# A change to a kernel

A Trainium2 kernel in Tile. Each change is traced through the code before it is run; then its result is given, and at the end why.

## The inputs

From the reference program:

~~~python
D_MODEL = 1024
BATCH = 1
SEQ = 1024
DEPTH = 1
N_HEADS = 8
HEAD_DIM = 64
ATTN_WIDTH = N_HEADS * HEAD_DIM
N_IDX_HEADS = 8
IDX_DIM = 64
TOPK_MAX = 256
Q_BLOCK = 128
CONV_CH = 512
CONV_KERNEL = 31
D_FF = -(-8 * D_MODEL // (3 * 256)) * 256
PLE_DIM = 256
EPS = 1e-6
IN_SIZES = (ATTN_WIDTH, ATTN_WIDTH, ATTN_WIDTH, N_IDX_HEADS * IDX_DIM, IDX_DIM,
            N_IDX_HEADS, 2 * CONV_CH, D_MODEL, D_MODEL)
IN_WIDTH = sum(IN_SIZES)
kernel_name = "hybrid_dsa_conformer_gated_block"
_first_inputs = setup_inputs
_narrow_inputs = setup_inputs
~~~

The reference program's inputs, by name, type and shape:

~~~text
x: float32 [1, 1024, 1024]
p: float32 [1, 1, 1024, 256]
g_mix: float32 [1, 1024]
w_in: float32 [1, 1024, 5192]
g_q: float32 [1, 64]
g_k: float32 [1, 64]
conv_w: float32 [1, 31, 1, 512]
conv_b: float32 [1, 512]
conv_ln_g: float32 [1, 512]
conv_ln_b: float32 [1, 512]
w_attn_o: float32 [1, 512, 1024]
w_conv_o: float32 [1, 512, 1024]
w_out: float32 [1, 1024, 1024]
g_ffn: float32 [1, 1024]
w_ffn_gate: float32 [1, 1024, 2816]
w_ffn_up: float32 [1, 1024, 2816]
w_ffn_down: float32 [1, 2816, 1024]
g_ple: float32 [1, 1024]
w_ple_gate: float32 [1, 1024, 1024]
w_ple_proj: float32 [1, 256, 1024]
~~~

## The kernel

This version passes the check below.

~~~python
from contextlib import ExitStack
import numpy as np
import concourse.bacc as bacc
import concourse.bass as bass
import concourse.tile as tile
from concourse import mybir
from concourse._compat import with_exitstack
from concourse.bass_utils import run_bass_kernel_spmd
from concourse.masks import make_identity
F32 = mybir.dt.float32
FR = mybir.dt.float32r
BF16 = mybir.dt.bfloat16
F16 = mybir.dt.float16
I32 = mybir.dt.int32
AF = mybir.ActivationFunctionType
ALU = mybir.AluOpType
PSUM = bass.MemoryType.PSUM
DRAM = bass.MemoryType.DRAM
P = 128
S = 1024
D = 1024
H = 512
NH = 8
HD = 64
CC = 512
TAPS = 31
TOPK = 256
EPS = 1e-6
BIG = 3.0e38
NEG = -1.0e30
MASKED = 1.5e38
PSCALE = 4096.0
UNITS = 39
WBUFS = 3
RAWS = 2
SQ_N = (2, 2, 2, 2, 0, 0, 0, 0)
IX1 = (0, 0, 1, 1, 1, 1, 1, 1)
IXT = (0, 2, 2, 2, 2, 2, 3, 3)
MIX = 'iic' * 12
T_C, C_C = (2, 2, 2), (4, 4, 4)
T_G, G_C = 2, (4,) * 16
T_K, K_C = 3, (4, 4, 4, 4)
V_C, V_NORM = (5, 5, 50, 50), (0, 0, 0, 1)
FILL = (2, 2, 2, 2, 2, 1, 1, 1)
FIRST = (0, 1)
PAIRS = tuple(range(2, 22, 2))
CHUNKS = ((0, 1, 2, 3), (4, 5, 6, 7), (8, 9, 10, 11), (12, 13, 14, 15), (20, 21), (16, 17, 18, 19))
DOWN = [0, 4, 8, 12, 16, 18]
V_MIX, V_FFN, V_PLE = 0, 8, 16
V_GQ, V_GK = 24, 25
V_CB, V_LG, V_LB = 26, 30, 34
V_CW = 38
V_N = 38 + 4 * TAPS
@with_exitstack
def tile_layer(ctx: ExitStack, tc: tile.TileContext, A, out):
    nc = tc.nc
    pe, dve, act, pool, sp = nc.tensor, nc.vector, nc.scalar, nc.gpsimd, nc.sync
    cp = ctx.enter_context(tc.tile_pool(name="const", bufs=1))
    up = ctx.enter_context(tc.tile_pool(name="units", bufs=UNITS))
    gp = ctx.enter_context(tc.tile_pool(name="psg", bufs=2, space=PSUM))
    mp = ctx.enter_context(tc.tile_pool(name="psm", bufs=3, space=PSUM))
    fp = ctx.enter_context(tc.tile_pool(name="psf", bufs=1, space=PSUM))
    dp = ctx.enter_context(tc.tile_pool(name="spill", bufs=1, space=DRAM))
    cnt = [0]
    def nm(s):
        cnt[0] += 1
        return f"{s}_{cnt[0]}"
    def U(name="u", dt=F32, shape=(P, S)):
        return up.tile(list(shape), dt, tag="u", name=nm(name))
    def UW(tag, dt=FR):
        return up.tile([P, S], dt, tag=tag, name=nm(tag), bufs=RAWS if tag == "raw" else WBUFS)
    def C(shape, dt=F32, name="c"):
        n = nm(name)
        return cp.tile(list(shape), dt, tag=n, name=n)
    def PG():
        return gp.tile([P, S], F32, tag="g", name=nm("g"))
    def PM(shape=(P, 512)):
        return mp.tile(list(shape), F32, tag="m", name=nm("m"))
    vecs = C((P, V_N), name="vecs")
    ident = C((P, P), name="ident")
    make_identity(nc, ident)
    ones = C((P, 1), name="ones")
    pool.memset(ones, 1.0)
    mhalf = C((P, 16), name="mhalf")
    pool.memset(mhalf, -0.5)
    headsel = C((P, 2), name="headsel")
    pool.memset(headsel, 0.0)
    for u in range(2):
        pool.memset(headsel[64 * u:64 * u + 64, u:u + 1], 1.0)
    def pump(gen, k=1):
        for _ in range(k):
            next(gen, None)
    def chain(*gens):
        for g in gens:
            yield from g
    def mv(dst, src):
        sp.dma_start(dst.bitcast(F32), src.bitcast(F32))
    def vec(c):
        return vecs[:, c:c + 1]
    def load_w(src):
        n = src.shape[-1]
        raw = UW("raw", F32)[:, :n]
        sp.dma_start(raw, src)
        return raw
    def split_w(raw, lo_eng, keep):
        n = raw.shape[-1]
        hi, lo = (U("wk", FR), U("wk", FR)) if keep else (UW("whi")[:, :n], UW("wlo")[:, :n])
        act.activation(hi, raw, AF.Copy)
        lo_eng.tensor_tensor(lo, raw, hi.bitcast(F32), op=ALU.subtract)
        return hi, lo
    HV = [slice(0, 512), slice(512, 1024)]
    plan, loaded, made = [], [], []
    def want(name, i=None, eng=None, keep=False):
        plan.append((name, i, eng or dve, keep))
    def load(n):
        while len(loaded) < min(n, len(plan)):
            n_, i_ = plan[len(loaded)][:2]
            loaded.append(load_w(A[n_] if i_ is None else A[n_][i_]))
    def stage(n):
        while len(made) < min(n, len(plan)):
            load(len(made) + 1)
            made.append(split_w(loaded[len(made)], *plan[len(made)][2:]))
    def weights(name, i=None, ahead=2):
        at_ = weights.at
        assert plan[at_][:2] == (name, i), (plan[at_], name, i)
        stage(at_ + ahead)
        load(at_ + ahead + 1)
        weights.at += 1
        t = made[at_]
        made[at_] = None
        return t
    weights.at = 0
    def split_x(hi, lo, x, lo_eng=None):
        act.activation(hi, x, AF.Copy)
        (lo_eng or dve).tensor_tensor(lo, x, hi.bitcast(F32), op=ALU.subtract)
    def gemm(groups, W, X, k0=0, k1=None, fill=None, per=()):
        K = len(W)
        for k in range(k0, K if k1 is None else k1):
            if fill is not None:
                pump(fill, per[k])
            for t, (wi, xi) in enumerate(((0, 0), (0, 1), (1, 0))):
                for ps, sl in groups:
                    pe.matmul(ps, lhsT=W[k][wi], rhs=X[k][xi][:, sl],
                              start=(k == 0 and t == 0), stop=(k == K - 1 and t == 2))
    def halves(ps):
        return [(ps[:, 0:512], slice(0, 512)), (ps[:, 512:1024], slice(512, 1024))]
    def wk(wt, K, off=0, width=P, stride=P):
        return [(wt[0][:, off + k * stride: off + k * stride + width],
                 wt[1][:, off + k * stride: off + k * stride + width]) for k in range(K)]
    def rstd_of(sumsq_ps, scale, width):
        ms = up.tile([P, 16], F32, tag="s64", name=nm("ms"), bufs=4)[:, :width]
        dve.tensor_scalar(ms, sumsq_ps, scale, EPS, op0=ALU.mult, op1=ALU.add)
        r = up.tile([P, 16], F32, tag="s64", name=nm("r"), bufs=4)[:, :width]
        pool.tensor_tensor(r, ms, mhalf[:, :width], op=ALU.pow)
        return r
    def colsum(x, tbs):
        ps = PM()
        for i, tb in enumerate(tbs):
            pe.matmul(ps[:, i:i + 1], lhsT=x[:, tb * P:(tb + 1) * P], rhs=ones,
                      start=True, stop=True)
        return ps[:, :len(tbs)]
    def replicate(r, n):
        reps = []
        for h in range(0, n, 4):
            ps = PM()
            for i in range(4):
                pe.transpose(ps[:, i * P:(i + 1) * P], r[:, h + i:h + i + 1].to_broadcast([P, P]), ident)
            reps.append(ps)
        return reps
    def accum_sq(ss, x, sl):
        sq = U("sq")
        act.activation(sq[:, sl], x[:, sl], AF.Square)
        if ss[0] is None:
            ss[0] = sq
        else:
            dve.tensor_tensor(ss[0][:, sl], ss[0][:, sl], sq[:, sl], op=ALU.add)
    def rms_stats(acc, hs):
        tbs = list(range(hs[0] * 4, hs[-1] * 4 + 4))
        return rstd_of(colsum(acc, tbs), 1.0 / D, len(tbs))
    def rms_apply(xs, gcol, hs, HI, LO, r):
        sl = slice(hs[0] * 512, hs[-1] * 512 + 512)
        rep = replicate(r, 4 * len(hs))
        h, prev = None, None
        for k in range(len(xs) + 1):
            if k < len(xs):
                h = U("h")
                for r_, hf in zip(rep, hs):
                    s_ = HV[hf]
                    dve.scalar_tensor_tensor(h[:, s_], xs[k][:, s_], vec(gcol + k), r_, op0=ALU.mult, op1=ALU.mult)
            if prev is not None:
                split_x(HI[k - 1][:, sl], LO[k - 1][:, sl], prev[:, sl], pool if k % 2 else dve)
            prev = h
            yield
    for i in range(2):
        want("w_pp", i)
    want("w_kiwi")
    for i in range(4):
        want("w_qi", i)
    for i in range(4):
        want("w_ca", i)
        want("w_cg", i)
    for n in range(8):
        want("w_ga", n)
        want("w_gc", n)
    for name in ("w_k", "w_v", "w_q", "w_co", "w_ao"):
        for i in range(4):
            want(name, i, pool if name in ("w_co", "w_ao") else dve)
    for i in range(16):
        want("w_out", i % 8, dve)
    for f in FIRST:
        want("w_fg", f, dve, f != FIRST[0])
        want("w_fu", f, dve, f != FIRST[0])
    xs = []
    spill_pw = []
    hhi = [U("hhi", FR) for _ in range(8)]
    hlo = [U("hlo", FR) for _ in range(8)]
    hT = list(zip(hhi, hlo))
    gqk = C((P, 1), name="gqk")
    wi = C((P, 8, 8), name="wi")
    ppw = []
    def x_loads(n):
        for _ in range(n):
            t = U("x")
            sp.dma_start(t, A["xT"][len(xs)])
            xs.append(t)
    def pw_block(n, pT, then):
        ps = PG()
        wt = wk(ppw[n // 4], 2, off=(n % 4) * 256)
        if n:
            gemm(halves(ps), wt, pT)
        else:
            for h in halves(ps):
                gemm([h], wt, pT)
        then()
        o = U("pw")
        if n in (1, 3):
            dve.tensor_copy(o, ps)
        else:
            act.activation(o, ps, AF.Copy)
        d = dp.tile([P, S], F32, tag=f"pw{n}", name=nm("pw"))
        sp.dma_start(d, o)
        spill_pw.append(d)
    def start():
        pin = [[U("p")[:, 0:512] for _ in range(2)] for _ in HV]
        ws = [slice(0, 256), slice(256, 1024)]
        raws = [U("pw"), UW("raw", F32)]
        for i in range(2):
            sp.dma_start(pin[i][0], A["pT"][0][:, HV[i]])
            sp.dma_start(raws[i][:, ws[i]], A["w_pp"][0][:, ws[i]])
            sp.dma_start(pin[i][1], A["pT"][1][:, HV[i]])
        loaded.append(None)
        x_loads(4)
        load(2)
        x_loads(4)
        sp.dma_start(vecs, A["vecs"])
        load(3)
        whi, wlo = UW("whi"), UW("wlo")
        made.append((whi, wlo))
        pT = [(U("phi", FR), U("plo", FR)) for _ in range(2)]
        for i, sl in enumerate(HV):
            split_x(whi[:, ws[i]], wlo[:, ws[i]], raws[i][:, ws[i]])
            for k in range(2):
                split_x(pT[k][0][:, sl], pT[k][1][:, sl], pin[i][k], pool if i else dve)
        ppw.append(weights("w_pp", 0, 1))
        acc = [None]
        sqs = list(xs)
        def between(n):
            if n == 2:
                stage(2)
            for _ in range(SQ_N[n]):
                accum_sq(acc, sqs.pop(0), slice(0, S))
        for n in range(8):
            if n == 4:
                ppw.append(weights("w_pp", 1, 1))
            pw_block(n, pT, lambda: between(n))
            if n == 4:
                r0 = rms_stats(acc[0], (0, 1))
                dve.tensor_tensor(gqk, vec(V_GQ), vec(V_GK), op=ALU.mult)
            if n == 5:
                stage(3)
                load(4)
            if n == 7:
                stage(4)
                load(5)
            if n == 5:
                ap_ = rms_apply(xs, V_MIX, (0, 1), hhi, hlo, r0)
            if n >= 5:
                pump(ap_)
        return ap_
    kih = U("kih", FR)
    kil = U("kil", FR)
    wiT = U("wiT")
    def first_blocks(ap_):
        wt = weights("w_kiwi")
        ps = PG()
        gk = [(ps[0:72, HV[0]], HV[0]), (ps[0:72, HV[1]], HV[1])]
        wk_ = wk(wt, 8, width=72, stride=72)
        wq = weights("w_qi", 0, 1)
        pq = PG().rearrange("p (a b) -> p a b", a=2)
        for k in range(8):
            if k == 5:
                stage(5)
                load(6)
            pump(ap_, 1 if k < 7 else 9)
            if k < 5:
                gemm(gk, wk_, hT, k, k + 1)
                gemm(qi_groups(pq), wk(wq, 8), hT, k, k + 1)
        gemm(gk, wk_, hT, 5)
        act.activation(kih[0:64], ps[0:64], AF.Copy)
        dve.tensor_tensor(kil[0:64], ps[0:64], kih[0:64].bitcast(F32), op=ALU.subtract)
        mv(kih[64:128], kih[0:64])
        mv(kil[64:128], kil[0:64])
        dve.tensor_copy(wiT[0:8], ps[64:72])
        gemm(qi_groups(pq), wk(wq, 8), hT, 5)
        qi_out(0, pq)
    def qi_groups(ps):
        return [(ps[:, 0, 0:384], slice(256, 640)), (ps[:, 1, 0:384], slice(640, 1024))]
    def qi_out(j, ps):
        hi, lo = U("qih", FR), U("qil", FR)
        hv = hi[:, 0:768].rearrange("p (a b) -> p a b", a=2)
        lv = lo[:, 0:768].rearrange("p (a b) -> p a b", a=2)
        act.activation(hv, ps[:, :, 0:384], AF.Copy)
        dve.tensor_tensor(lv, ps[:, :, 0:384], hv.bitcast(F32), op=ALU.subtract)
        for u in range(2):
            q = qis[2 * j + u]
            rows = slice(64 * u, 64 * u + 64)
            mv(q[0:64, 0:768], hi[rows, 0:768])
            mv(q[64:128, 0:768], lo[rows, 0:768])
    keep = C((P, P), name="keep")
    pool.memset(keep, MASKED)
    pool.affine_select(out=keep, in_=keep, pattern=[[-1, P]], compare_op=ALU.is_ge,
                       fill=-MASKED, base=0, channel_multiplier=1)
    bias = {b: C((P, P * (b + 1)), BF16, name="bias") for b in range(8)}
    for b in range(2):
        pool.memset(bias[b], 0.0)
        blk = bias[b][:, P * b: P * b + P]
        pool.affine_select(out=blk, in_=blk, pattern=[[-1, P]], compare_op=ALU.is_ge,
                           fill=NEG, base=0, channel_multiplier=1)
    YB = list(range(2, 8))
    yt = {}
    for bs in ((7,), (6,), (5,), (4, 2), (3,)):
        t = U("Y")
        at_ = 0
        for b in bs:
            yt[b] = t[:, at_:at_ + P * (b + 1)]
            at_ += P * (b + 1)
    def ysl(b):
        return yt[b]
    def spans(n):
        n = max(n, 256)
        return (1, n) if n <= 512 else (2, n // 2)
    def view(ps, n):
        a, w = spans(n)
        return ps.rearrange("p (a b) -> p a b", a=2)[:, 0:a, 0:w]
    def idx_head(b, h):
        n = P * (b + 1)
        a, w = spans(n)
        for i in range(a):
            ks = slice(i * w, (i + 1) * w)
            ps = PM()[:, :w]
            for t, kk in enumerate((kih, kil)):
                pe.matmul(ps, lhsT=qis[h][:, P * b - 256: P * b - 128], rhs=kk[:, ks], start=(t == 0), stop=(t == 1))
            y = ysl(b)[:, ks]
            rel = U("rel")[:, :w]
            act.activation(rel, ps, AF.Relu, scale=HD ** -0.5)
            if h == 0:
                dve.tensor_scalar(y, rel, wi[:, b, 0:1], None, op0=ALU.mult)
            else:
                dve.scalar_tensor_tensor(y, rel, wi[:, b, h:h + 1], y, op0=ALU.mult, op1=ALU.add)
        if h == NH - 1:
            d = ysl(b)[:, P * b:]
            dve.tensor_tensor(d, d, keep, op=ALU.min)
    def idx_scores(bs, hs):
        for h in hs:
            for b in bs:
                idx_head(b, h)
                yield
    ix1 = [idx_scores((7, 6, 5), (2 * j, 2 * j + 1)) for j in range(4)]
    ix2 = idx_scores((4, 3, 2), range(NH))
    qis = [U("qis", FR) for _ in range(NH)]
    def qi_block(j):
        wt = weights("w_qi", j)
        ps = PG().rearrange("p (a b) -> p a b", a=2)
        gemm(qi_groups(ps), wk(wt, 8), hT, fill=ix1[j - 2] if j > 1 else None, per=IX1)
        if j == 1:
            pw = PM()
            for tb in range(8):
                pe.transpose(pw[:, tb * 8:tb * 8 + 8], wiT[0:8, tb * P:(tb + 1) * P], ident[0:8, 0:8])
            dve.tensor_scalar(wi.rearrange("p a b -> p (a b)"), pw[:, 0:64], float(NH) ** -0.5, None, op0=ALU.mult)
        qi_out(j, ps)
    junk = C((P, S), BF16, name="junk")
    junka = C((P, S), BF16, name="junka")
    equal = C((P, S), BF16, name="equal")
    EXPS = (126, 63, 32, 16, 8, 4, 2, 1)
    class Search:
        def __init__(self, YB, on_act):
            self.YB, self.on_act, nb = YB, on_act, len(YB)
            self.cn, self.sg, self.kk, self.lim, self.tr, self.d, self.base = (
                C((P, nb), name=n) for n in ("cn", "sg", "kk", "lim", "tr", "d", "base"))
            pool.memset(self.tr, 2.0 ** -126)
        def signs(self, i):
            b, c = self.YB[i], slice(i, i + 1)
            y, n = ysl(b), P * (b + 1)
            dve.tensor_scalar(junk[:, :n], y, 0.0, 0.0, op0=ALU.is_ge, op1=ALU.add, accum_out=self.cn[:, c])
            dve.tensor_scalar(self.d[:, c], self.cn[:, c], float(TOPK), None, op0=ALU.is_ge)
            dve.tensor_scalar(self.sg[:, c], self.d[:, c], 2.0, -1.0, op0=ALU.mult, op1=ALU.add)
            dve.tensor_scalar(y, y, self.sg[:, c], None, op0=ALU.mult)
            dve.tensor_scalar(self.kk[:, c], self.d[:, c], float(n - 2 * TOPK + 1), float(TOPK),
                              op0=ALU.mult, op1=ALU.add)
            two, less = (2.0, float(-2 - n)) if self.on_act else (1.0, -1.0)
            dve.tensor_scalar(self.lim[:, c], self.kk[:, c], two, less, op0=ALU.mult, op1=ALU.add)
        def count(self):
            for i, b in enumerate(self.YB):
                n, c = P * (b + 1), slice(i, i + 1)
                if self.on_act:
                    act.activation(junka[:, :n], ysl(b), AF.Sign, scale=-1.0, bias=self.tr[:, c],
                                   accum_out=self.cn[:, c])
                else:
                    dve.tensor_scalar(junk[:, :n], ysl(b), self.tr[:, c], 0.0, op0=ALU.is_lt, op1=ALU.add,
                                      accum_out=self.cn[:, c])
            dve.tensor_tensor(self.d, self.cn, self.lim, op=ALU.is_le)
        def step(self, i):
            self.count()
            if i == 0:
                dve.tensor_tensor(self.tr, self.tr, self.d, op=ALU.mult)
                dve.tensor_scalar(self.tr, self.tr, 2.0 ** EXPS[0], None, op0=ALU.mult)
            elif i <= 8:
                this, nxt = EXPS[i - 1], EXPS[i] if i < 8 else 0
                yes, no = 2.0 ** nxt, 2.0 ** (nxt - this)
                dve.tensor_scalar(self.d, self.d, yes - no, no, op0=ALU.mult, op1=ALU.add)
                dve.tensor_tensor(self.tr, self.tr, self.d, op=ALU.mult)
                if i == 8:
                    dve.tensor_copy(self.base, self.tr)
                    dve.tensor_scalar(self.tr, self.tr, 1.5, None, op0=ALU.mult)
            else:
                dve.scalar_tensor_tensor(self.d, self.d, -1.0 if i == 31 else -0.5, self.base, op0=ALU.add, op1=ALU.mult)
                dve.scalar_tensor_tensor(self.tr, self.d, 2.0 ** (8 - i), self.tr, op0=ALU.mult, op1=ALU.add)
        def settle(self):
            if self.on_act:
                for i, b in enumerate(self.YB):
                    n, c = P * (b + 1), slice(i, i + 1)
                    dve.tensor_scalar(junk[:, :n], ysl(b), self.tr[:, c], 0.0, op0=ALU.is_le, op1=ALU.add,
                                      accum_out=self.cn[:, c])
                dve.tensor_tensor(self.d, self.cn, self.kk, op=ALU.is_lt)
                dve.scalar_tensor_tensor(self.d, self.d, 0.75 * 2.0 ** -23, self.tr, op0=ALU.mult, op1=ALU.mult)
                dve.tensor_tensor(self.tr, self.tr, self.d, op=ALU.add)
            dve.tensor_tensor(self.tr, self.tr, self.sg, op=ALU.mult)
        def mask(self, i):
            b, c = self.YB[i], slice(i, i + 1)
            n = P * (b + 1)
            dve.tensor_scalar(ysl(b), ysl(b), self.sg[:, c], None, op0=ALU.mult)
            eq = equal[:, :n]
            dve.tensor_scalar(junk[:, :n], ysl(b), self.tr[:, c], 0.0, op0=ALU.is_gt, op1=ALU.add, accum_out=self.cn[:, c])
            dve.tensor_scalar(self.kk[:, c], self.cn[:, c], -1.0, float(TOPK), op0=ALU.mult, op1=ALU.add)
            dve.tensor_scalar(eq, ysl(b), self.tr[:, c], None, op0=ALU.is_equal)
            pre = junk.bitcast(F16)[:, :n]
            dve.tensor_tensor_scan(pre, eq, eq, 0.0, op0=ALU.add, op1=ALU.bypass)
            dve.scalar_tensor_tensor(eq, pre, self.kk[:, c], eq, op0=ALU.is_le, op1=ALU.mult)
            dve.scalar_tensor_tensor(eq, ysl(b), self.tr[:, c], eq, op0=ALU.is_gt, op1=ALU.add)
            dve.tensor_scalar(bias[b], eq, -1.0, -NEG, op0=ALU.add, op1=ALU.mult)
    def search(bs, on_act):
        s = Search(bs, on_act)
        for i in range(len(bs)):
            s.signs(i)
        yield
        for i in range(32):
            s.step(i)
            yield
        s.settle()
        for i in range(len(bs)):
            s.mask(i)
            yield
    glu = []
    cain = {}
    def conv_a(j, fill=None, per=()):
        wa = weights("w_ca", j)
        ps = PG()
        gemm(halves(ps), wk(wa, 8), hT, fill=fill, per=per)
        a = U("ca")
        act.activation(a, ps, AF.Copy)
        cain[j] = a
    def conv_g(j, fill=None, per=()):
        wg = weights("w_cg", j)
        ps = PG()
        gemm(halves(ps), wk(wg, 8), hT, fill=fill, per=per)
        s = U("cs")
        act.activation(s, ps, AF.Sigmoid)
        g = U("glu")
        pool.tensor_tensor(g, cain.pop(j), s, op=ALU.mult)
        glu.append(g)
    cacc = {}
    def tap(j, i):
        sh = TAPS - 1 - i
        return glu[j][:, :S - sh], slice(sh, S), vec(V_CW + j * TAPS + i)
    def conv_taps(j, taps):
        acc = U("cacc")
        cacc[j] = acc
        act.activation(acc, glu[j], AF.Identity, scale=tap(j, TAPS - 1)[2], bias=vec(V_CB + j))
        for i in taps:
            g, sl, w = tap(j, i)
            dve.scalar_tensor_tensor(acc[:, sl], g, w, acc[:, sl], op0=ALU.mult, op1=ALU.add)
            yield
    def conv_norm():
        ys = [cacc[j] for j in range(4)]
        t1, t2 = U("t1"), U("t2")
        dve.tensor_tensor(t1, ys[0], ys[1], op=ALU.add)
        dve.tensor_tensor(t2, ys[2], ys[3], op=ALU.add)
        dve.tensor_tensor(t1, t1, t2, op=ALU.add)
        yield
        cs = colsum(t1, range(8))
        mu = up.tile([P, 16], F32, tag="s64", name=nm("mu"), bufs=4)[:, :8]
        dve.tensor_scalar(mu, cs, 1.0 / CC, None, op0=ALU.mult)
        yield
        rep = replicate(mu, 8)
        acc = [None]
        for j in range(4):
            for sl, r_ in zip(HV, rep):
                dve.tensor_tensor(ys[j][:, sl], ys[j][:, sl], r_, op=ALU.subtract)
            accum_sq(acc, ys[j], slice(0, S))
        yield
        r = rstd_of(colsum(acc[0], range(8)), 1.0 / CC, 8)
        yield
        rep = replicate(r, 8)
        for j in range(4):
            for sl, r_ in zip(HV, rep):
                dve.tensor_tensor(ys[j][:, sl], ys[j][:, sl], r_, op=ALU.mult)
        for j in range(4):
            act.activation(ys[j], ys[j], AF.Silu, scale=vec(V_LG + j), bias=vec(V_LB + j))
            hi, lo = U("chi", FR), U("clo", FR)
            dve.tensor_copy(hi, ys[j])
            pool.tensor_tensor(lo, ys[j], hi.bitcast(F32), op=ALU.subtract)
            cT.append((hi, lo))
    cT = []
    VW = 2 + 3 * HD
    vall = []
    def v_block(j):
        wt = weights("w_v", j)
        ps = PG()
        gemm(halves(ps), wk(wt, 8), hT)
        vt = U("vt")
        act.activation(vt, ps, AF.Copy)
        return vt
    def v_turn(j, vt):
        pt = PG()
        for tb in range(8):
            pe.transpose(pt[:, tb * P:(tb + 1) * P], vt[:, tb * P:(tb + 1) * P], ident)
        pv = pt.rearrange("p (t h c) -> p t h c", t=8, h=2)
        r = U("vr")
        rv = r.rearrange("p (t h c) -> p t h c", t=8, h=2)
        for u in range(2):
            vv = U("vall", BF16, (P, 8, VW))
            parts = [vv[:, :, 2 + 64 * i: 66 + 64 * i] for i in range(3)]
            act.activation(parts[0], pv[:, :, u], AF.Copy)
            dve.tensor_tensor(rv[:, :, u], pv[:, :, u], parts[0], op=ALU.subtract)
            dve.tensor_tensor(vv[:, :, 0:2], rv[:, :, u, 0:2], rv[:, :, u, 0:2], op=ALU.is_equal)
            act.activation(parts[1], rv[:, :, u], AF.Copy)
            dve.tensor_tensor(parts[2], rv[:, :, u], parts[1], op=ALU.subtract)
            vall.append(vv)
    spill_g = {}
    def gate_block(which, n):
        wt = weights("w_gc" if which else "w_ga", n)
        ps = PG()
        gemm(halves(ps), wk(wt, 8), hT)
        s = U("sg")
        act.activation(s, ps, AF.Sigmoid)
        d = dp.tile([P, S], F32, tag=f"sg{which}{n}", name=nm("sgd"))
        sp.dma_start(d, s)
        spill_g[which, n] = d
    qd, kd = [], []
    def to_dram(hi, lo, dst, name):
        ds = []
        for t, part in ((hi, "h"), (lo, "l")):
            tag = nm(name + part)
            d = dp.tile([P, S], FR, tag=tag, name=tag)
            mv(d, t)
            ds.append(d)
        dst.append(ds)
    rq, nrq = [], []
    def qk_gemm(which, j):
        wt = weights("w_k" if which else "w_q", j)
        ps = PG()
        gemm(halves(ps), wk(wt, 8), hT)
        sq = U("sq")
        act.activation(sq, ps, AF.Square)
        if which:
            o = U("k")
            act.activation(o, ps, AF.Copy, scale=gqk)
            return sq, o
        hi, lo = U("qh", FR), U("ql", FR)
        split_x(hi, lo, ps)
        to_dram(hi, lo, qd, "qd")
        return sq, None
    def qk_stats(sq):
        st = PM()
        for tb in range(8):
            pe.matmul(st[:, 2 * tb:2 * tb + 2], lhsT=sq[:, tb * P:(tb + 1) * P], rhs=headsel, start=True, stop=True)
        return rstd_of(st[:, 0:16], 1.0 / HD, 16)
    def q_scales(r):
        for dst, sign in ((rq, 1.0), (nrq, -1.0)):
            t = up.tile([P, 16], F32, tag="rq", name=nm("rq"), bufs=8)
            dve.tensor_scalar(t, r, sign * HD ** -0.5, None, op0=ALU.mult)
            dst.append(t)
    def k_stats(sq, o):
        r = qk_stats(sq)
        rb = U("rb")
        act.activation(rb.rearrange("p (t h c) -> p t h c", t=8, h=2),
                       r.rearrange("p (t h) -> p t h", t=8).unsqueeze(3).to_broadcast([P, 8, 2, HD]), AF.Copy)
        return o, rb
    def k_norm(o, rb):
        for hf, sl in enumerate(HV):
            rp = PM()
            for tb in range(4):
                c = hf * 512 + tb * P
                pe.transpose(rp[:, tb * P:(tb + 1) * P], rb[:, c:c + P], ident)
            dve.tensor_tensor(o[:, sl], o[:, sl], rp, op=ALU.mult)
        hi, lo = U("kh", FR), U("kl", FR)
        split_x(hi, lo, o)
        to_dram(hi, lo, kd, "kd")
    aT = []
    stk = {}
    def att_prep(j):
        (qh, ql), (kh, kl) = qd[j], kd[j]
        for u in range(2):
            rows = slice(64 * u, 64 * u + 64)
            a, b0, b1 = U("qst", FR), U("kst", FR), U("kst", FR)
            mv(a[0:64], qh[rows])
            mv(a[64:128], ql[rows])
            for o in (0, 64):
                mv(b0[o:o + 64], kh[rows])
                mv(b1[o:o + 64], kl[rows])
            stk[2 * j + u] = a, b0, b1
    avs = {}
    class Unit:
        def __init__(self, j, b):
            self.j, self.b, self.n = j, b, P * (b + 1)
            self.a, self.w = spans(self.n)
            self.mx = up.tile([P, 2], F32, tag="s2", name=nm("mx"), bufs=12)
            self.nmx = up.tile([P, 2], F32, tag="s2", name=nm("nmx"), bufs=12)
            self.lg, self.pt, self.o = [None, None], [None, None], None
        def scores(self, u):
            qs, k0, k1 = stk[2 * self.j + u]
            a, w, n, b = self.a, self.w, self.n, self.b
            ps = PG()
            pv = view(ps, n)
            for t, kk in enumerate((k0, k1)):
                for i in range(a):
                    pe.matmul(pv[:, i], lhsT=qs[:, b * P:(b + 1) * P], rhs=kk[:, i * w:(i + 1) * w],
                              start=(t == 0), stop=(t == 1))
            lg = U("lg")
            dve.tensor_tensor_reduce(
                out=lg[:, :n].rearrange("p (a b) -> p a b", a=a), in0=pv[:, :, 0:min(w, n)],
                in1=bias[b].rearrange("p (a b) -> p a b", a=a),
                scale=1.0, scalar=-BIG, op0=ALU.add, op1=ALU.max, accum_out=self.mx[:, u:u + 1])
            self.lg[u] = lg
        def negmax(self):
            dve.tensor_tensor(self.nmx, self.mx, nrq[self.j][:, 2 * self.b:2 * self.b + 2], op=ALU.mult)
        def exp(self, u):
            h = 2 * self.b + u
            lg = self.lg[u][:, :self.n]
            act.activation(lg, lg, AF.Exp, scale=rq[self.j][:, h:h + 1], bias=self.nmx[:, u:u + 1])
        def turn(self, u):
            n, lg = self.n, self.lg[u]
            hl = U("pt", F16, (P, 2 * S))
            hi, lo = hl[:, :S], hl[:, S:]
            for c0 in range(0, n, 512):
                cw = min(512, n - c0)
                pt = PM()
                for c in range(0, cw, P):
                    pe.transpose(pt[:, c:c + P], lg[:, c0 + c:c0 + c + P], ident)
                act.activation(hi[:, c0:c0 + cw], pt[:, :cw], AF.Copy, scale=PSCALE)
                dve.scalar_tensor_tensor(lo[:, c0:c0 + cw], pt[:, :cw], PSCALE, hi[:, c0:c0 + cw],
                                         op0=ALU.mult, op1=ALU.subtract)
            self.pt[u] = hi, lo
            self.lg[u] = None
        def values(self, u):
            if u == 0:
                self.o = PM()
            hi, lo = self.pt[u]
            oo = self.o[:, u * VW:(u + 1) * VW]
            for kb in range(self.b + 1):
                vv = vall[2 * self.j + u][:, kb]
                pe.matmul(oo, lhsT=hi[:, kb * P:(kb + 1) * P], rhs=vv, start=(kb == 0), stop=False)
                pe.matmul(oo[:, 0:130], lhsT=lo[:, kb * P:(kb + 1) * P], rhs=vv[:, 0:130],
                          start=False, stop=(kb == self.b))
            self.pt[u] = None
        def finish(self):
            j = self.j
            if j not in avs:
                avs[j] = U("attn")
            avv = avs[j].rearrange("p (b h c) -> p b h c", b=8, h=2)
            o2 = self.o[:, 0:2 * VW].rearrange("p (u x) -> p u x", u=2)
            rc = up.tile([P, 2], F32, tag="s2", name=nm("rc"), bufs=12)
            dve.reciprocal(rc, o2[:, :, 0])
            sm = U("osum")[:, 0:6 * HD].rearrange("p (u i c) -> p u i c", u=2, i=3)
            for u in range(2):
                act.activation(sm[:, u], o2[:, u, 2:VW].rearrange("p (i c) -> p i c", i=3), AF.Copy,
                               scale=rc[:, u:u + 1])
            pool.tensor_tensor(sm[:, :, 1], sm[:, :, 1], sm[:, :, 2], op=ALU.add)
            pool.tensor_tensor(avv[:, self.b], sm[:, :, 0], sm[:, :, 1], op=ALU.add)
    def att_turn(j, half):
        av = avs[j]
        if len(aT) == j:
            aT.append((U("ahi", FR), U("alo", FR)))
        ps = PM()
        for i in range(4):
            c = half * 512 + i * P
            pe.transpose(ps[:, i * P:(i + 1) * P], av[:, c:c + P], ident)
        return j, half, ps
    def att_split(j, half, ps):
        hi, lo = (t[:, HV[half]] for t in aT[j])
        dve.tensor_copy(hi, ps)
        dve.tensor_tensor(lo, ps, hi.bitcast(F32), op=ALU.subtract)
    spill_c = {}
    def co_blocks():
        def fetch(n):
            g = U("scl")
            sp.dma_start(g, spill_g[1, n])
            return g
        nxt = fetch(0)
        for n2 in range(4):
            wt = weights("w_co", n2)
            for i in range(2):
                n = 2 * n2 + i
                g = nxt
                d = dp.tile([P, S], F32, tag=f"cg{n}", name=nm("cgd"))
                for sl in HV:
                    ps = fp.tile([P, 512], F32, tag="f", name=nm("f"))
                    for k in range(4):
                        gemm([(ps, sl)], wk(wt, 4, off=512 * i), cT, k, k + 1)
                        if k == 3:
                            dve.tensor_tensor(g[:, sl], g[:, sl], ps, op=ALU.mult)
                        if sl == HV[1] and k == 0 and n < 7:
                            nxt = fetch(n + 1)
                        yield
                sp.dma_start(d, g)
                spill_c[n] = d
    ct = chain(*(conv_taps(j, range(TAPS - 1)) for j in range(4)))
    cn_ = conv_norm()
    t1, t2 = search((7, 6, 5, 4), True), search((3, 2), False)
    def mixed():
        for c in MIX:
            pump({"i": ix2, "c": ct}[c])
            yield
    ixt = mixed()
    with tc.manual_schedule():
        first_blocks(start())
        for j in range(1, 4):
            qi_block(j)
        conv_a(0, ix1[2], IX1)
        conv_g(0, ix1[3], IX1)
        for n, f in ((1, conv_a), (2, conv_g), (3, conv_a)):
            f((n + 1) // 2, ixt, IXT)
        pump(ixt, 60)
    for n, f in enumerate((conv_g, conv_a, conv_g)):
        f((n + 1) // 2 + 2)
        pump(t1, T_C[n])
        pump(t2, T_C[n])
        pump(ct, C_C[n])
    for n in range(16):
        gate_block(n % 2, n // 2)
        pump(t1, T_G)
        pump(t2, T_G)
        pump(ct, G_C[n])
    xk, rk = {}, {}
    def k_step(i):
        if i in xk:
            rk[i] = k_stats(*xk.pop(i))
        if i - 1 in rk:
            k_norm(*rk.pop(i - 1))
    for i in range(4):
        xk[i] = qk_gemm(1, i)
        pump(t1, T_K)
        pump(t2, T_K)
        k_step(i - 1)
        pump(ct, K_C[i])
    vt = {}
    for i in range(4):
        vt[i] = v_block(i)
        k_step(3 + i)
        if i:
            v_turn(i - 1, vt.pop(i - 1))
        pump(ct, V_C[i])
        pump(cn_, V_NORM[i])
    xq = {}
    for i in range(4):
        xq[i] = qk_gemm(0, i)
        if i == 0:
            pump(cn_)
            v_turn(3, vt.pop(3))
        else:
            q_scales(qk_stats(xq.pop(i - 1)[0]))
        if i == 2:
            att_prep(0)
        pump(cn_)
    co = co_blocks()
    todo = [(j, b) for j in range(4) for b in (range(7, -1, -1) if j % 2 == 0 else range(8))]
    N = len(todo)
    un = {}
    with tc.manual_schedule():
        for i in range(-2, N + 1):
            new, nxt, cur, old = None, un.get(i + 1), un.get(i), un.pop(i - 1, None)
            if i + 2 < N:
                new = un[i + 2] = Unit(*todo[i + 2])
            if i == 0:
                r3 = qk_stats(xq.pop(3)[0])
            if i == 2:
                q_scales(r3)
            if i % 8 == 2 and i < 24:
                att_prep(i // 8 + 1)
            fill = FILL[cur.b] if 0 <= i < N else 0
            for u in range(2):
                if new:
                    new.scores(u)
                if u < fill:
                    pump(co)
                if 0 <= i < N:
                    cur.turn(u)
                if old:
                    old.values(u)
                if nxt:
                    nxt.exp(u)
                if u + 2 < fill:
                    pump(co)
            if new:
                new.negmax()
            if old:
                old.finish()
            if i > 4 and i % 4 == 1:
                j, odd = (i - 5) // 8, (i - 5) % 8 // 4
                att_split(*att_turn(j, (1 - odd) if j % 2 == 0 else odd))
    pump(co, 64)
    att_split(*att_turn(3, 1))
    mhi, mlo, sg_, cg_ = [], [], {}, {}
    def merge_load(n):
        sg_[n], cg_[n] = U("sal"), U("cgl")
        sp.dma_start(sg_[n], spill_g[0, n])
        sp.dma_start(cg_[n], spill_c[n])
    for n in range(2):
        merge_load(n)
    for n2 in range(4):
        wt = weights("w_ao", n2)
        for i in range(2):
            n = 2 * n2 + i
            if n + 2 < 8:
                merge_load(n + 2)
            g = sg_.pop(n)
            ps = PG()
            gemm(halves(ps), wk(wt, 4, off=512 * i), aT)
            dve.tensor_tensor(g, g, ps, op=ALU.mult)
            dve.tensor_tensor(g, g, cg_.pop(n), op=ALU.add)
            mhi.append(U("mhi", FR))
            mlo.append(U("mlo", FR))
            split_x(mhi[n], mlo[n], g, dve)
    mT = list(zip(mhi, mlo))
    x2, spill_x = [], []
    for n in range(8):
        t = U("x2")
        sp.dma_start(t, A["xT"][n])
        x2.append(t)
        spill_x.append(dp.tile([P, S], F32, tag=f"x2{n}", name=nm("x2d")))
    class Norm:
        def __init__(self, gcol, HI=None, LO=None):
            self.gcol, self.HI, self.LO = gcol, HI, LO
            self.acc, self.r = [None], None
        def square(self, n, sl):
            accum_sq(self.acc, x2[n], sl)
        def stats(self, hf):
            self.r = rms_stats(self.acc[0], (hf,))
        def apply(self, hf):
            pump(rms_apply(x2, self.gcol, (hf,), self.HI, self.LO, self.r), 99)
    XS, B12, B21 = {}, [], []
    def parts(u):
        return u[:, 0:512], u[:, 512:1024]
    def x_unit(dst, a, lo_eng=None):
        u = U("xc", FR)
        split_x(*parts(u), a, lo_eng)
        dst.append(parts(u))
    def xs(i):
        return XS.setdefault(i, [])
    def norm_half(hf, r):
        sl = HV[hf]
        rep = replicate(r, 4)[0]
        yield
        for k in range(9):
            if k < 8:
                h = x2[k][:, sl]
                dve.scalar_tensor_tensor(h, h, vec(V_FFN + k), rep, op0=ALU.mult, op1=ALU.mult)
            if k:
                x_unit((B12 if k < 5 else xs(5)) if hf else (xs(2) if k < 5 else B21), x2[k - 1][:, sl])
            yield
    SUMS = {4: ((4, 0), ALU.subtract, (0, 0)), 3: ((0, 1), ALU.subtract, (4, 1)), 1: ((0, 0), ALU.add, (4, 1)),
            6: ((0, 0), ALU.add, (0, 1)), 7: ((4, 0), ALU.add, (4, 1))}
    def sum_units(*iks, lo_eng=None):
        todo = []
        for j, (i, k) in enumerate(iks):
            (p, u), op, (q, v) = SUMS[i]
            if j % 2 == 0:
                t = U("xsum")
            a = t[:, HV[j % 2]]
            dve.tensor_tensor(a, x2[p + k][:, HV[u]], x2[q + k][:, HV[v]], op=op)
            todo.append((xs(i), a))
        for dst, a in todo:
            x_unit(dst, a, lo_eng)
    nf = [Norm(V_FFN) for _ in range(2)]
    def out_block(n, hf, before=None):
        wt = weights("w_out", n)
        pump(before or iter(()), 2)
        ps = PG()
        gemm([(ps[:, 0:512], HV[hf])], wk(wt, 8), mT)
        dve.tensor_tensor(x2[n][:, HV[hf]], x2[n][:, HV[hf]], ps[:, 0:512], op=ALU.add)
        nf[hf].square(n, HV[hf])
        sp.dma_start(spill_x[n][:, HV[hf]], x2[n][:, HV[hf]])
    for n in range(8):
        out_block(n, 0)
    spill_h = {}
    def hidden(f, s, sl):
        if f not in spill_h:
            spill_h[f] = dp.tile([P, S], F32, tag=f"hd{f}", name=nm("hd"))
        sp.dma_start(spill_h[f][:, sl], s[:, sl])
    firsts = {}
    def gate_up(f, s, hf, X, between=()):
        sl, half = HV[hf], slice(0, 512)
        between = [b or (lambda: None) for b in between] + [lambda: None] * (3 - len(between))
        for name in ("w_fg", "w_fu"):
            if (name, f) not in firsts:
                firsts[name, f] = weights(name, f)
            wt = firsts[name, f]
            ps = PG()
            if name == "w_fg":
                gemm([(ps[:, half], half)], wk(wt, 8), X, 0, 5)
                between[0]()
                gemm([(ps[:, half], half)], wk(wt, 8), X, 5)
                act.activation(s[:, sl], ps[:, half], AF.Silu)
                between[1]()
            else:
                gemm([(ps[:, half], half)], wk(wt, 8), X)
                dve.tensor_tensor(s[:, sl], s[:, sl], ps[:, half], op=ALU.mult)
                hidden(f, s, sl)
                between[2]()
    raws = {}
    def pair_load(m):
        name, i = m
        ra, rb = UW("raw", F32), UW("raw", F32)
        for t, c, j in ((ra, 0, 0), (ra, 1, 1), (rb, 0, 1), (rb, 1, 0)):
            sp.dma_start(t[:, HV[c]], A[name][i + c][:, HV[j]])
        raws[m] = ra, rb
    pairs = {}
    def pair_make(m, lo34_eng=None):
        ra, rb = raws.pop(m)
        if m[0] == "w_fg":
            h52, h34, lo52, lo34 = UW("whi"), UW("whi"), UW("wlo"), UW("wlo")
        else:
            h52, h34, lo52, lo34 = (U("w2", FR) for _ in range(4))
        ds, one, h67, lo67 = U("wd"), U("one", FR), UW("whi"), UW("wlo")
        L, R = HV
        split_x(h34, lo34, ra, lo34_eng)
        dve.tensor_tensor(ds[:, L], ra[:, L], ra[:, R], op=ALU.add)
        split_x(one[:, L], one[:, R], ds[:, L])
        dve.tensor_tensor(ds[:, L], rb[:, R], ra[:, L], op=ALU.subtract)
        dve.tensor_tensor(ds[:, R], ra[:, R], rb[:, L], op=ALU.subtract)
        dve.tensor_tensor(rb, rb, ra, op=ALU.add)
        split_x(h52, lo52, rb)
        split_x(h67, lo67, ds)
        pairs[m] = {5: (h52[:, L], lo52[:, L]), 2: (h52[:, R], lo52[:, R]),
                    3: (h34[:, L], lo34[:, L]), 4: (h34[:, R], lo34[:, R]),
                    1: (one[:, L], one[:, R]),
                    6: (h67[:, L], lo67[:, L]), 7: (h67[:, R], lo67[:, R])}
    def strassen(m, then={}):
        W = pairs.pop(m)
        L, R = HV
        s, r0, r1 = U("s25"), U("c0"), U("c1")
        def product(ps, i):
            gemm([(ps, slice(0, 512))], wk(W[i], 4), XS[i])
        def others(i):
            then.get(i, lambda: None)()
        p25, p43 = PG(), PG()
        product(p25[:, L], 2)
        act.activation(s[:, L], p25[:, L], AF.Copy)
        product(p43[:, L], 4)
        dve.tensor_tensor(r1[:, L], s[:, L], p43[:, L], op=ALU.add)
        others(4)
        product(p25[:, R], 5)
        act.activation(s[:, R], p25[:, R], AF.Copy)
        product(p43[:, R], 3)
        others(5)
        dve.tensor_tensor(r0[:, L], p43[:, L], s[:, R], op=ALU.subtract)
        dve.tensor_tensor(r0[:, R], s[:, R], p43[:, R], op=ALU.add)
        dve.tensor_tensor(r1[:, R], p43[:, R], s[:, L], op=ALU.subtract)
        others(3)
        ps = PM()
        product(ps, 1)
        dve.tensor_tensor(r0[:, L], r0[:, L], ps, op=ALU.add)
        dve.tensor_tensor(r1[:, R], r1[:, R], ps, op=ALU.add)
        others(1)
        ps = PM()
        product(ps, 6)
        dve.tensor_tensor(r1[:, R], r1[:, R], ps, op=ALU.add)
        ps = PM()
        product(ps, 7)
        dve.tensor_tensor(r0[:, L], r0[:, L], ps, op=ALU.subtract)
        return r0, r1
    gate = {}
    def gated(m, rr):
        if m[0] == "w_fg":
            for t in rr[::-1]:
                act.activation(t, t, AF.Silu)
            gate[m[1]] = rr
        else:
            g = gate.pop(m[1])
            for u in (1, 0):
                dve.tensor_tensor(g[u], g[u], rr[u], op=ALU.mult)
                hidden(m[1] + u, g[u], slice(0, S))
    ms = [(name, i) for i in PAIRS for name in ("w_fg", "w_fu")]
    with tc.manual_schedule():
        nh = None
        for n in range(8):
            out_block(n, 1, nh)
            if n == 0:
                nf[0].stats(0)
            if n == 1:
                nh = norm_half(0, nf[0].r)
                pump(nh)
        pump(nh, 9)
        hs = [U("sil") for _ in FIRST]
        one_of = lambda i, lo_eng=None: lambda: sum_units(*((i, k) for k in range(4)), lo_eng=lo_eng)
        def later_half():
            pump(norm_half(1, nf[1].r), 99)
        def pair0():
            pair_load(ms[0])
            one_of(4, pool)()
        def pair1():
            pair_load(ms[1])
        def six_seven(k):
            return lambda: (sum_units((6, k), (7, k)), sum_units((6, k + 1)), sum_units((7, k + 1), lo_eng=pool))
        gate_up(FIRST[0], hs[0], 0, xs(2) + B21, (lambda: nf[1].stats(1), later_half))
        gate_up(FIRST[1], hs[1], 0, xs(2) + B21, (None, None, pair0))
        gate_up(FIRST[0], hs[0], 1, B12 + xs(5), (None, one_of(3), lambda: pair_make(ms[0])))
        gate_up(FIRST[1], hs[1], 1, B12 + xs(5), (None, one_of(1), pair1))
        gated(ms[0], strassen(ms[0], {4: six_seven(0), 5: six_seven(2), 1: lambda: pair_make(ms[1], pool)}))
    pair_load(ms[2])
    aa = {}
    def hidden_load(ci, fs=None):
        for f in fs or CHUNKS[ci]:
            h, hi, lo = U("hd"), U("fah", FR), U("fal", FR)
            sp.dma_start(h, spill_h[f])
            split_x(hi, lo, h)
            aa.setdefault(ci, []).append((hi, lo))
    def x2_load(n):
        x2[n] = U("x2")
        sp.dma_start(x2[n], spill_x[n])
    for ci, fs in enumerate(CHUNKS):
        for i in list(range(len(fs))) * (2 if ci == len(CHUNKS) - 1 else 1):
            want("w_fd", DOWN[ci] + i, dve)
    for i in range(16):
        want("w_pg", i % 8, dve)
    for j, m in enumerate(ms[1:-1], 1):
        pair_make(ms[j + 1])
        gated(m, strassen(m, {3: lambda: pair_load(ms[j + 2])} if j + 2 < len(ms) else {}))
    def down(ci, hs, between={}):
        fs = CHUNKS[ci]
        m = len(fs)
        pern = 8 // m
        sl = slice(hs[0] * 512, hs[-1] * 512 + 512)
        for n in range(8):
            between.get(n, lambda: None)()
            if n % pern == 0:
                wt = weights("w_fd", DOWN[ci] + n // pern)
            ps = PG()
            gemm([(ps[:, HV[h]], HV[h]) for h in hs], wk(wt, m, off=n % pern * m * P), aa[ci])
            dve.tensor_tensor(x2[n][:, sl], x2[n][:, sl], ps[:, sl], op=ALU.add)
            yield n
    def load_next(ci, at_):
        return {n: (lambda f=f: hidden_load(ci + 1, (f,))) for n, f in zip(at_, CHUNKS[ci + 1])}
    with tc.manual_schedule():
        def back(*fs):
            return lambda: hidden_load(0, fs)
        stage(1)
        load(2)
        rr = strassen(ms[-1], {4: back(*CHUNKS[0][:2]), 5: back(*CHUNKS[0][2:])})
        for n in range(2):
            x2_load(n)
        gated(ms[-1], rr)
        for ci in range(len(CHUNKS) - 1):
            nxt = load_next(ci, (2, 3, 5, 6))
            for n in down(ci, (0, 1), nxt):
                if ci == 0 and n < 6:
                    x2_load(n + 2)
    phi = [U("phi", FR) for _ in range(8)]
    plo = [U("plo", FR) for _ in range(8)]
    np_ = [Norm(V_PLE, phi, plo) for _ in range(2)]
    ci = len(CHUNKS) - 1
    for hf in range(2):
        for n in down(ci, (hf,)):
            np_[hf].square(n, HV[hf])
            if hf and n == 0:
                np_[0].stats(0)
            if hf and n == 2:
                np_[0].apply(0)
    gT = list(zip(phi, plo))
    for hf in range(2):
        sl = HV[hf]
        for n in range(8):
            wt = weights("w_pg", n)
            pwl = U("pwl")
            sp.dma_start(pwl[:, sl], spill_pw[n][:, sl])
            ps, s, o = PG(), U("psig"), U("o")
            parts = 2 if hf and n == 7 else 1
            w = 512 // parts
            for c in range(sl.start, sl.stop, w):
                cs = slice(c, c + w)
                pc = ps[:, c - sl.start:c - sl.start + w]
                gemm([(pc, cs)], wk(wt, 8), gT)
                if hf == 0 and n == 0:
                    np_[1].stats(1)
                if hf == 0 and n == 2:
                    np_[1].apply(1)
                act.activation(s[:, cs], pc, AF.Sigmoid)
                dve.tensor_tensor(s[:, cs], s[:, cs], pwl[:, cs], op=ALU.mult)
                dve.tensor_tensor(o[:, cs], s[:, cs], x2[n][:, cs], op=ALU.add)
                sp.dma_start(out[n][:, cs], o[:, cs])
def _blocks(w, cols):
    K, N = w.shape
    w = w.reshape(K // P, P, N // cols, cols)
    return np.ascontiguousarray(w.transpose(2, 1, 0, 3)).reshape(N // cols, P, (K // P) * cols)
def _pairs(b, m):
    n = b.shape[0]
    return np.ascontiguousarray(b.reshape(n // m, m, P, -1).transpose(0, 2, 1, 3)).reshape(n // m, P, -1)
def arrays(inputs):
    i = {k: np.asarray(v) for k, v in inputs.items()}
    w = i["w_in"][0]
    cut = {}
    at = 0
    for name, n in (("w_q", H), ("w_k", H), ("w_v", H), ("w_qi", H), ("w_kiwi", HD + 8), ("w_ca", CC), ("w_cg", CC),
                    ("w_ga", D), ("w_gc", D)):
        cut[name] = w[:, at:at + n]
        at += n
    a = {}
    a["xT"] = np.ascontiguousarray(i["x"][0].T).reshape(8, P, S)
    a["pT"] = np.ascontiguousarray(i["p"][0, 0].T).reshape(2, P, S)
    for name, m in cut.items():
        a[name] = _blocks(m, HD + 8 if name == "w_kiwi" else P)
    a["w_kiwi"] = a["w_kiwi"][0]
    a["w_pp"] = _pairs(_blocks(i["w_ple_proj"][0], P), 4)
    a["w_co"] = _pairs(_blocks(i["w_conv_o"][0], P), 2)
    a["w_ao"] = _pairs(_blocks(i["w_attn_o"][0], P), 2)
    a["w_out"] = _blocks(i["w_out"][0], P)
    a["w_fg"] = _blocks(i["w_ffn_gate"][0], P)
    a["w_fu"] = _blocks(i["w_ffn_up"][0], P)
    wd = i["w_ffn_down"][0]
    a["w_fd"] = np.concatenate([_pairs(_blocks(wd[fs[0] * P:(fs[-1] + 1) * P], P), 8 // len(fs)) for fs in CHUNKS])
    a["w_pg"] = _blocks(i["w_ple_gate"][0], P)
    def cols(v):
        return v.reshape(-1, P).T
    gq, gk = i["g_q"][0], i["g_k"][0]
    cw = i["conv_w"][0][:, 0]
    a["vecs"] = np.ascontiguousarray(np.concatenate(
        [cols(i["g_mix"][0]), cols(i["g_ffn"][0]), cols(i["g_ple"][0]),
         cols(np.concatenate([gq, gq])), cols(np.concatenate([gk, gk])),
         cols(i["conv_b"][0]), cols(i["conv_ln_g"][0]), cols(i["conv_ln_b"][0])]
        + [cw[:, j * P:(j + 1) * P].T for j in range(4)], axis=1))
    return a
def kernel(**inputs):
    nc = bacc.Bacc("TRN2", target_bir_lowering=False, num_devices=1)
    arr = arrays(inputs)
    aps = {k: nc.dram_tensor(k, v.shape, mybir.dt.from_np(v.dtype), kind="ExternalInput").ap() for k, v in arr.items()}
    out = nc.dram_tensor("out_0_dram", (8, P, S), F32, kind="ExternalOutput").ap()
    with tile.TileContext(nc, schedule_with_timeline_sim=True) as tc:
        tile_layer(tc, aps, out)
    r = run_bass_kernel_spmd(nc, [arr], core_ids=[0])
    o = r.results[0]["out_0_dram"]
    return np.ascontiguousarray(o.reshape(D, S).T).reshape(1, S, D)
~~~

## The check

Each version is built for the chip and then run in the instruction-level simulator with its race detector on. The run must end, and the outputs must be finite and agree with the reference within bounds. A version can fail by a data race, a semaphore race, a deadlock, NaN or inf, wrong values, a read of memory that it has not written, or a refusal by the build. The simulator fills memory that was never written with NaN and refuses most reads of bytes that still belong to an earlier tile. Tile gives a tile its slot at its first write; tiles of one tag take their slots in the order in which the code first writes them, while other ready work may be reordered; a deadlock over slots is found when the kernel is built.

## Change 1, to the kernel above

~~~diff
--- before.py
+++ after.py
@@ -199,10 +199,14 @@
     for i in range(4):
         want("w_ca", i)
         want("w_cg", i)
-    for n in range(8):
+    for n in range(7):
         want("w_ga", n)
         want("w_gc", n)
-    for name in ("w_k", "w_v", "w_q", "w_co", "w_ao"):
+    for name in ("w_k", "w_v", "w_q", "w_g", "w_co", "w_ao"):
+        if name == "w_g":
+            want("w_ga", 7)
+            want("w_gc", 7)
+            continue
         for i in range(4):
             want(name, i, pool if name in ("w_co", "w_ao") else dve)
     for i in range(16):
@@ -756,7 +760,7 @@
         pump(t1, T_C[n])
         pump(t2, T_C[n])
         pump(ct, C_C[n])
-    for n in range(16):
+    for n in range(14):
         gate_block(n % 2, n // 2)
         pump(t1, T_G)
         pump(t2, T_G)
@@ -792,6 +796,8 @@
         if i == 2:
             att_prep(0)
         pump(cn_)
+    for n in range(14, 16):
+        gate_block(n % 2, n // 2)
     co = co_blocks()
     todo = [(j, b) for j in range(4) for b in (range(7, -1, -1) if j % 2 == 0 else range(8))]
     N = len(todo)
~~~

### Trace

1. Hunks in order.
   - Plan: `w_ga`/`w_gc` 0..6 stay in place, and index 7 of each moves between `w_q` and `w_co` (tags raw, whi, wlo).
   - Gate loop: 16 trips become 14, so there are fewer pumps of `t1`, `t2` and `ct`.
   - After the q loop: `gate_block(0,7)` and `gate_block(1,7)` are added. Each uses one `PG` tile, one `U("sg")`, one DRAM spill, and all of `hT`.

2. Does the weight order still match? `weights` asserts `plan[at_][:2] == (name, i)`. Calls now run ga/gc 0..6, k, v, q, ga 7, gc 7, co. The plan lists the same order, and the `"w_g"` entry takes `continue` before the inner loop. The assertion holds.

3. Do the searches still finish before `bias` is read? `t1` needs 1+32+4 = 37 pumps. It gets 6 + 14·2 + 4·3 = 46. `t2` needs 35 and gets the same 46. Both finish in the k loop.

4. Do the convolution taps finish? `ct` has 4·30 = 120 yields. Pumps: 12 from `MIX`, 12 from `C_C`, 56 from the gates, 16 from `K_C`, giving 96; then 5 and 5 make 106, and the 50 at v trip 2 finishes it. The first `pump(cn_)` comes at v trip 3, so `cacc[0..3]` are complete.

5. Are the spills written before they are read? `spill_g[0,7]` and `spill_g[1,7]` are filled before `co_blocks` is pumped and before `merge_load`. Names and bytes agree.

6. Slots of tag "u": `UNITS = 39`. When does `conv_norm` create `cT`? Its nexts: v trip 3 reaches yield 1; q trip 0 pumps twice and reaches yield 3; q trip 1 reaches yield 4; q trip 2 runs the tail, writing four `chi` and four `clo`. `att_prep(0)` runs in the same trip just before, writing 2·3 = 6 units.

7. Live units when q trip 3 wants its own:
   - `hT`: 16.
   - `vall`: 8 (all made by `v_turn(3)` at q trip 0).
   - `stk` of head pair 0: 6, read only by `scores` in attention.
   - `cT`: 8, read only by `co_blocks`.
   
   That totals 38. `sq` of trip 2 is a 39th until `qk_stats(xq.pop(2)[0])`; those matmuls need only `PM` and can run, so it can go.

8. `qk_gemm(0, 3)` then first writes `sq`, `qh`, `ql`, in that order. `sq` takes slot 39. It is released only by `r3 = qk_stats(xq.pop(3)[0])` at attention `i == 0`, which follows `scores` of two units whose `lg` tiles come later in the same tag. So `qh` needs a 40th unit and `ql` a 41st.

9. How did the earlier code get those slots? There the last readers of `hT` were the matmuls of `qk_gemm(0, 3)` itself. They write `ps` and need no new unit, so all 16 `hT` units were free before `sq`, `qh`, `ql` were written. Now `hT` has later readers: the matmuls of both added `gate_block` calls.

10. Can those matmuls run ahead, as other ready work, and release `hT`? `PG` has `bufs=2`. The `ps` of q trip 3 holds one slot until `split_x(hi, lo, ps)` has read it, and that waits for `qh` and `ql`. Gate 14 may take the other slot and multiply, but its `act.activation(s, ps, AF.Sigmoid)` writes `sg`, which comes after `ql` in tag order. Gate 15's `ps` needs one of these two slots, and neither is released. So `hT` stays read-pending.

11. Could any other of the 38 leave? `stk` needs `scores`, whose `lg` comes after `ql`. `cT` needs `co` pumped inside the attention section; its first `fetch` takes `U("scl")`, also after `ql`. `vall` needs `values`, after `turn`, after `lg`. The k units `kh`/`kl` have gone to DRAM and the conv accumulators end with `clo`, so neither counts. No exit exists.

12. Is the tail at q trip 2 itself feasible? At `clo3`: 16+8+6 fixed, 8 `cT` and one `ys` make 39 once the trip-2 `sq` is gone. That fits exactly, so the first stop is at `qh` of trip 3.

13. Weighing: plan order, pump counts and spills close. The slot cycle holds on every schedule: `qh` waits for `hT`, `hT` for gate 15's matmuls, those for a `PG` slot, and that slot for `qh`. The forecast is a deadlock over unit slots, found at the build, before any value is computed.

Verdict before the run: it deadlocks (chance of passing: 5 in 100).

### Result

The version deadlocked.

~~~text
DeadlockException: Deadlock detected!
Tile qh_630_4246 (needed by I-4248, InstActivation from kernel.py::134) is waiting for a slot of tag 'u' of pool 'units' (bufs=39); all of that tag's slots are held by chi_617_4170, chi_619_4175, chi_621_4180, chi_623_4185, clo_618_4171, clo_620_4176, clo_622_4181, clo_624_4186, hhi_10_90, hhi_11_91, hhi_12_92, hhi_13_93, hhi_6_86, hhi_7_87, hhi_8_88, hhi_9_89, hlo_14_94, hlo_15_95, hlo_16_96, hlo_17_97, hlo_18_98, hlo_19_99, hlo_20_100, hlo_21_101, kst_610_4134, kst_611_4135, kst_613_4143, kst_614_4144, qst_609_4133, qst_612_4142, sq_629_4244, vall_535_3635, vall_536_3641, vall_544_3719, vall [cut]
Tile g_648_4336 (needed by I-4337, InstMatmult from kernel.py::143) is waiting for a slot of tag 'g' of pool 'psg' (bufs=2); all of that tag's slots are held by g_628_4195, g_642_4277.
If the tiles on a line above must be live at the same time, raise bufs= for their tag or give some of them another tag.
  line 1173, in kernel: with tile.TileContext(nc, schedule_with_timeline_sim=True) as tc:
~~~

## Trying a fix

Steps 8 to 10 found it: `qh_630` is the 40th unit, `sq_629` holds the last slot, and `g_628`, `g_642` block `g_648`, gate 15's product, so `hhi`/`hlo` stay held (list cut after `vall`). Both gates must precede `qk_gemm(0, 3)`, `hT`'s last reader again.

~~~diff
--- before.py
+++ after.py
@@ -203,10 +203,9 @@
         want("w_ga", n)
         want("w_gc", n)
-    for name in ("w_k", "w_v", "w_q", "w_g", "w_co", "w_ao"):
-        if name == "w_g":
-            want("w_ga", 7)
-            want("w_gc", 7)
-            continue
+    for name in ("w_k", "w_v", "w_q", "w_co", "w_ao"):
         for i in range(4):
+            if (name, i) == ("w_q", 3):
+                want("w_ga", 7)
+                want("w_gc", 7)
             want(name, i, pool if name in ("w_co", "w_ao") else dve)
     for i in range(16):
@@ -788,4 +787,7 @@
     xq = {}
     for i in range(4):
+        if i == 3:
+            for n in range(14, 16):
+                gate_block(n % 2, n // 2)
         xq[i] = qk_gemm(0, i)
         if i == 0:
@@ -797,6 +799,4 @@
             att_prep(0)
         pump(cn_)
-    for n in range(14, 16):
-        gate_block(n % 2, n // 2)
     co = co_blocks()
     todo = [(j, b) for j in range(4) for b in (range(7, -1, -1) if j % 2 == 0 else range(8))]
~~~

After q trip 2, 38 units stay live and its `sq` can leave through `qk_stats`, so each `sg` takes slot 39 in turn and leaves by its spill. The last product then frees the 16 units of `hT` before `sq`, `qh` and `ql` need slots. The plan follows the new call order. The remaining risk is that `qk_stats` of trip 2 must run ahead of the gates' sigmoids, and that the simulator has not yet run this order. Chance of passing: 85 in 100.

The patched version passed the check.

The pass shows that the patched order fits in the slots and matches the plan; the patched version was not run on a chip. It cures the fault for the check, giving up only the place behind q trip 3. "Both gates must precede" is too strong: one block could stay behind, since its product can take the second `g` slot and release `hT`. No run tested that, or any one hunk alone.

## Why change 1 failed

The deciding rule, from the check's text and the message: a tag's tiles take slots in the order in which the code first writes them, and a slot frees only after its tile's last use.

Before the change the same `split_x(hi, lo, ps)` stood in the q block, but the last readers of `hT` were the matmuls of `qk_gemm(0, 3)` into `ps`. They need no new unit, so 16 slots could come free for the writes that follow.

On a chip. The build stops while the instructions are being ordered, so no program exists and nothing reaches a chip.

The trace in hindsight. The forecast was right. Steps 7 to 10 decide it and hold: 38 units plus `sq` match the message's holders, with `vall` taken as 8 where the list is cut, and the two-slot `g` tag blocks the second moved gate. The result bears out that step 12's tail fits, since all four `clo` tiles hold slots, and that the earlier `sq` could leave. The counts of steps 3 and 4 (37, 35 and 120) recount correctly, though that build stop does not test them. The patched version keeps the same pumps and passes, so the searches and the taps do finish in time.

To carry over. When a change moves a reader of long-lived tiles past later first writes in the same pool tag, count the slots live at each of those writes, and check whether the moved reader needs a slot, of that tag or another, that cannot free until the blocked instruction has run.
